# A change to a kernel

A Trainium2 kernel in Tile. Each change is traced through the code before it is run; then its result is given, and at the end why.

## The inputs

From the reference program:

~~~python
D_MODEL = 1024
BATCH = 1
SEQ = 256
DEPTH = 2
GRID_W = 64
EPS = 1e-6
NA_HEADS = 8
NA_HEAD_DIM = 64
NA_WIN_R = 8
NA_WIN_C = 16
NA_QCOLS = 16
NA_KCOLS = 2 * NA_WIN_C
GLA_HEADS = 4
GLA_DK = 64
GLA_DV = 128
GLA_GATE_RANK = 16
GLA_GATE_TAU = 16.0
GLA_CHUNK = 64
MLA_HEADS = 4
MLA_Q_RANK = 256
MLA_KV_RANK = 256
MLA_NOPE = 128
MLA_ROPE = 64
MLA_V = 128
MLA_QBLOCK = 128
ROPE_THETA = 10000.0
D_FF = 2816
N_BRANCH = 3
NA_W = NA_HEADS * NA_HEAD_DIM
GLA_QK_W = GLA_HEADS * GLA_DK
GLA_V_W = GLA_HEADS * GLA_DV
MLA_QK_HEAD = MLA_NOPE + MLA_ROPE
MLA_V_W = MLA_HEADS * MLA_V
IN_SPLITS = (NA_W, NA_W, NA_W,
             GLA_QK_W, GLA_QK_W, GLA_V_W, GLA_V_W, GLA_GATE_RANK, GLA_GATE_RANK,
             MLA_Q_RANK, MLA_KV_RANK, MLA_ROPE,
             N_BRANCH * D_MODEL)
D_IN = 6752
HEAD_DIM = 64
D_MIX = D_MODEL
FOX_HEADS = D_MIX // (4 * HEAD_DIM)
FOX_WIDTH = FOX_HEADS * HEAD_DIM
CONV_CH = D_MIX // 4
CONV_TAPS = 31
NSA_HEADS = D_MIX // (2 * HEAD_DIM)
def setup_inputs(seed=0):
    out = dict(first_inputs(seed))
    for name, value in second_inputs(seed + 1).items():
        if name != "x":
            out[name + "_2"] = value
    return out
def setup_inputs(seed=0):
    import zlib
    import numpy as np
    out = dict(_drawn_inputs(seed))
    spreads = {}
    factors = {'na_q_norm': 7.321,
     'na_k_norm': 7.357,
     'na_rpb': 3.915,
     'gla_gf_bias': 3.577,
     'gla_gb_bias': 3.606,
     'mla_cq_norm': 8.0,
     'mla_ckv_norm': 8.0,
     'mla_q_norm': 8.0,
     'mla_k_norm': 8.0,
     'norm_g_2': 6.583,
     'conv_b_2': 6.529,
     'conv_ln_g_2': 8.0,
     'conv_ln_b_2': 8.0,
     'cmp_pe_k_2': 8.0,
     'cmp_pe_v_2': 4.428,
     'final_g_2': 7.493,
     'gla_gb_up': 2.815}
    for name, (base, spread) in spreads.items():
        noise = np.random.default_rng([zlib.crc32(name.encode()), seed]).standard_normal(out[name].shape)
        drawn = base * np.exp(spread * noise) if base else spread * noise
        out[name] = jnp.asarray(drawn.astype(out[name].dtype))
    for name, factor in factors.items():
        out[name] = (out[name] * factor).astype(out[name].dtype)
    return out
~~~

## The kernel

This version passes the check below. Parts that the changes do not touch are left out, as marked.

~~~python
from contextlib import ExitStack
import numpy as np
import concourse.bass as bass
import concourse.tile as tile
from concourse import mybir
from concourse.masks import make_identity
F32 = mybir.dt.float32
F32R = mybir.dt.float32r
BF16 = mybir.dt.bfloat16
U32 = mybir.dt.uint32
AF = mybir.ActivationFunctionType
OP = mybir.AluOpType
AX = mybir.AxisListType
P = 128
T = 256
D = 1024
KD = 8
FF = 2816
NF = 22
W2CUT = ((0, 7), (7, 7), (14, 8))
EPS = 1e-6
NEG = -1e30
BIG = 3e38
UNITS = "a0 a1 a2 a3 f0 b0 f1 b1 b2 b3".split()
class Pack:
    def __init__(self):
        self.at, self.parts, self.n = {}, [], 0
    def add(self, name, a):
        a = np.asarray(a, np.float32).reshape(P, -1)
        self.at[name] = (self.n, self.n + a.shape[1])
        self.parts.append(a)
        self.n += a.shape[1]
    def array(self):
        return np.concatenate(self.parts, 1)
def chunks(v):
    return np.asarray(v).reshape(-1, P).T
def rows(v):
    v = np.asarray(v).reshape(1, -1)
    return np.broadcast_to(v, (P, v.shape[1]))
def constants():
# ... lines 41 to 54 left out
    c.add("window", np.where((ck >= c0) & (ck < c0 + 16), 0, np.float32(NEG)))
    def cs(half, theta, expo):
        inv = (theta ** (-expo)).astype(np.float32)
        ang = t.astype(np.float32)[:, None] * inv[None, :]
        ang = ang.astype(np.float64)
        f = lambda a: a.astype(np.float32).reshape(2, P, half).transpose(1, 0, 2)
        return f(np.cos(ang)), f(np.sin(ang))
    co, si = cs(32, 10000.0, np.arange(32) / 32)
# ... lines 63 to 69 left out
    e[:30] = np.tile(16 * np.arange(15) + 31, 2)
# ... lines 71 to 80 left out
def constants_2():
    c = Pack()
    i, h, t = np.arange(P), np.arange(4), np.arange(T)
    bd = np.broadcast_to((i[:, None] // 32 == h)[:, :, None], (P, 4, 64))
    c.add("bd", np.where(bd, 1.0, 0.0))
    tri = np.stack([((tb * P + i)[:, None] <= t[None, :]) for tb in range(2)], 1)
    c.add("cumT", np.where(tri, -1.0, 0.0))
    return c.array()
def masks_u32():
    i = np.arange(P)
    same = (i[:, None] // 64) == (i[None, :] // 64)
    r, q = i[:, None], i[None, :]
    return np.concatenate([same & (r <= q), same & (r > q)], 1).astype(np.uint32)
def lay(I):
    I = {k: np.asarray(v) for k, v in I.items()}
    A = {}
# ... lines 97 to 105 left out
    def aform(w, per):
        n = w.shape[1]
        return w.reshape(KD // per, per, P, n).transpose(0, 2, 1, 3).reshape(KD // per, P, per * n)
    def bform(w, per):
        k, m = w.shape[0] // P, w.shape[1] // P
        return w.reshape(k, P, m // per, per, P).transpose(2, 1, 3, 0, 4).reshape(m // per, P, per * k * P)
    def quarters(w):
        return w.reshape(2, 4, P, 4, 2, P).transpose(0, 3, 2, 4, 1, 5).reshape(2, 4, P, 1024)
    mA, mM, uq, ukv, mG, mB, mO, p1, up, rpb = ([] for _ in range(10))
    for l in range(2):
# ... lines 116 to 132 left out
        p.add("naq", np.tile(I["na_q_norm"][l], 2))
        p.add("nak", np.tile(I["na_k_norm"][l], 2))
# ... lines 135 to 192 left out
def fl(a):
    n = len(a.shape)
    return a if n == 2 else a.rearrange("p a b -> p (a b)" if n == 3 else "p a b c -> p (a b c)")
def cut(a, n):
    return a.rearrange("p (n d) -> p n d", n=n)
def wide(a, n):
    return a.unsqueeze(2).broadcast_to([a.shape[0], a.shape[1], n])
def over(a, n):
    return a.unsqueeze(1).broadcast_to([a.shape[0], n, a.shape[1]])
def tok(tb):
    return slice(tb * P, (tb + 1) * P)
class Kernel:
    LOOK = 2
    def __init__(s, es, tc, i, names):
        s.tc, s.nc, s.i, s.names = tc, tc.nc, i, names
        s.V, s.A, s.G, s.T = tc.nc.vector, tc.nc.scalar, tc.nc.gpsimd, tc.nc.tensor
        s.cp = es.enter_context(tc.tile_pool(name="cp", bufs=1))
        s.wp = es.enter_context(tc.tile_pool(name="wp", bufs=2))
        s.kp = es.enter_context(tc.tile_pool(name="kp", bufs=2))
        s.pd = es.enter_context(tc.tile_pool(name="pd", bufs=3, space=bass.MemoryType.PSUM))
        s.pa = es.enter_context(tc.tile_pool(name="pa", bufs=5, space=bass.MemoryType.PSUM))
        s.tasks, s.now, s.todo, s.there = [], 0, [], set()
    def C(s, name, shape, dt=F32):
        return s.cp.tile(shape, dt, tag=name, name=name)
    def W(s, tag, shape, dt=F32, bufs=2):
        return s.kp.tile(shape, dt, tag=tag, name=tag, bufs=bufs)
    def K2(s, name, shape, dt=F32):
        return s.kp.tile(shape, dt, tag="k2", name=name, bufs=12)
    def B4(s, name, shape, dt=F32):
        return s.kp.tile(shape, dt, tag="b4", name=name, bufs=13)
    def M2(s, name, shape, dt=F32):
        return s.kp.tile(shape, dt, tag="m2", name=name, bufs=5)
    def D(s):
        return s.pd.tile([P, 512], F32, tag="d", name="pd")
    def S(s):
        return s.pa.tile([P, 512], F32, tag="a", name="pa")
    def Y(s):
        return s.B4("yh", [P, 4, T], F32R), s.B4("yl", [P, 4, T], F32R)
    def stream(s, slabs):
        s.slabs, s.loaded, s.ready, s.pos = slabs, [], [], 0
    def fetch(s, between=(None,)):
# ... lines 234 to 237 left out
        raw = s.wp.tile([P, 1024], F32, tag="raw", name="raw", bufs=5)
# ... lines 239 to 245 left out
    def convert(s, n=1):
# ... lines 247 to 249 left out
        H = s.wp.tile([P, 1024], F32R, tag="H", name="H", bufs=3)
        L = s.wp.tile([P, 1024], F32R, tag="L", name="L", bufs=3)
        gs = gain() if gain else [None] * n
        w = cols // len(gs)
        def high(g, a):
            s.A.activation(H[:, a], raw[:, a], AF.Copy, **({} if g is None else {"scale": g}))
        def low(g, a):
            if g is None:
                s.V.tensor_tensor(L[:, a], raw[:, a], H[:, a].bitcast(F32), OP.subtract)
            else:
                s.V.scalar_tensor_tensor(L[:, a], raw[:, a], g, H[:, a].bitcast(F32), OP.mult, OP.subtract)
# ... lines 261 to 266 left out
    def flush(s):
        while s.todo:
            s.todo.pop(0)()
    def start(s, g, load):
        chunk = lambda k: s.nc.sync.dma_start(s.xT[:, k:k + 2], s.i["x"][:, k:k + 2])
        load()
        chunk(0)
# ... lines 274 to 286 left out
        for j in range(2):
            s.A.activation(q[j], fl(s.xT[:, 4 + 2 * j:6 + 2 * j]), AF.Square)
        s.V.tensor_tensor(q[0], q[0], q[1], OP.add)
        for j in range(2):
            s.V.tensor_tensor(s.ss, s.ss, q[0][:, j * T:(j + 1) * T], OP.add)
    def take(s, ahead=True):
        s.flush()
        r = s.ready.pop(0)
        if ahead:
            s.ahead()
        return r
    def ahead(s):
        s.fetch()
        s.convert()
    def spawn(s, gen, delay=2):
        t = [s.now + delay, gen]
        s.tasks.append(t)
        return t
    def tick(s):
        s.now += 1
        if s.todo:
            s.todo.pop(0)()
        for t in list(s.tasks):
            if t[0] <= s.now and t in s.tasks:
                s.step(t)
    def step(s, t):
        d = next(t[1], None)
        if d is None:
            s.tasks.remove(t)
        else:
            t[0] = s.now + d
    def begin(s, gen):
        t = s.spawn(gen)
        s.step(t)
        return t
    def until(s, *names):
        while not s.there.issuperset(names):
            yield 1
    def busy(s, ts):
        return any(t in s.tasks for t in ts)
    def need(s, ts):
        while s.busy(ts):
            s.tick()
    def mm3(s, out, lh, ll, rh, rl, start, stop):
        s.T.matmul(out, lh, rh, start=start, stop=False)
        s.T.matmul(out, lh, rl, start=False, stop=False)
        s.T.matmul(out, ll, rh, start=False, stop=stop)
    def split(s, h, l, src):
        s.A.activation(h, src, AF.Copy)
        s.V.tensor_tensor(l, src, h.bitcast(F32), OP.subtract)
    def rs(s, out, ss, n):
        s.G.tensor_scalar(out, ss, 1.0 / n, EPS, OP.mult, OP.add)
        s.G.tensor_tensor(out, out, s.mhalf[:, : out.shape[-1]], OP.pow)
    def trans(s, src, n, out=None):
        pt = s.S() if out is None else out
        for c in range(n):
            s.T.transpose(pt[:, tok(c)], src[:, tok(c)], s.ident)
        return pt
    def xn(s, k, g, sq=True):
        s.A.activation(s.xh[:, k], s.xT[:, k], AF.Copy, scale=g[:, k:k + 1])
        s.V.scalar_tensor_tensor(s.xl[:, k], s.xT[:, k], g[:, k:k + 1], s.xh[:, k].bitcast(F32), OP.mult, OP.subtract)
        if sq:
            s.xss(k)
    def xss(s, k):
        if k == 0:
            s.ss = s.W("ss", [P, T], bufs=1)
            s.G.tensor_tensor(s.ss, s.xT[:, k], s.xT[:, k], OP.mult)
        else:
            q = s.W("sq256", [P, T])
            s.G.tensor_tensor(q, s.xT[:, k], s.xT[:, k], OP.mult)
            s.G.tensor_tensor(s.ss, s.ss, q, OP.add)
    def stats(s, delay=4):
        ss = s.ss
        m, rb = s.m, s.rb = s.W("m", [P, 2]), s.W("rb", [P, T])
        def run():
            p = s.S()
            for tb in range(2):
                s.T.matmul(p[:, tb:tb + 1], ss[:, tok(tb)], s.ones[:, :1], start=True, stop=True)
            yield 1
            ms = s.W("ms", [P, 2])
            s.V.tensor_scalar(ms, p[:, :2], 1.0 / D, EPS, OP.mult, OP.add)
            s.G.tensor_tensor(m, ms, s.mhalf[:, :2], OP.pow)
            s.there.add("m")
            yield 1
            dg = s.W("dg", [P, 2, P], bufs=1)
            for tb in range(2):
                s.V.tensor_scalar(dg[:, tb], s.ident, m[:, tb:tb + 1], None, OP.mult)
            yield 1
            p = s.S()
            for tb in range(2):
                s.T.matmul(p[:, tok(tb)], s.ones, dg[:, tb], start=True, stop=True)
            yield 1
            s.A.activation(rb, p[:, :T], AF.Copy)
        s.there.discard("m")
        s.stat = s.spawn(run(), delay)
        return s.stat
    def group(s, cols, per, evac):
        ps = [s.D(), s.D()]
        for k0 in range(0, KD, per):
            H, L = s.take()
            for tb in range(2):
                o, t = ps[tb][:, :cols], tok(tb)
                for kk in range(per):
                    k, c = k0 + kk, slice(kk * cols, (kk + 1) * cols)
                    s.T.matmul(o, s.xh[:, k, t], H[:, c], start=(k == 0), stop=False)
                    s.T.matmul(o, s.xh[:, k, t], L[:, c], start=False, stop=False)
                    s.T.matmul(o, s.xl[:, k, t], H[:, c], start=False, stop=(k == KD - 1))
                if cols > 300 or tb:
                    s.tick()
                if k == KD - 1 and not tb:
                    ev = s.begin(evac(ps))
        return ev
    def col(s, out, nk, xh, xl, slab=None, at=0):
        H, L = slab or s.take()
        for k in range(nk):
            a = slice((at * nk + k) * P, (at * nk + k + 1) * P)
            s.mm3(out, H[:, a], L[:, a], xh(k), xl(k), k == 0, k == nk - 1)
            if k % 4 == 3:
                s.tick()
    def col2(s, late=False, p=None):
        p = s.D() if p is None else p
        if not late:
            for c in range(2):
                s.col(p[:, c * T:(c + 1) * T], KD, lambda k: s.xh[:, k], lambda k: s.xl[:, k])
            return p
        ws = [s.take(), s.take(False)]
        for ks in (range(6), range(6, KD)):
            for c, (H, L) in enumerate(ws):
                for k in ks:
                    a = tok(k)
                    s.mm3(p[:, c * T:(c + 1) * T], H[:, a], L[:, a], s.xh[:, k], s.xl[:, k], c + k == 0, c * k == KD - 1)
                    if k in (3, 7):
                        s.tick()
        s.ahead()
        return p
    def out_proj(s, scale, nextg, first, wait=lambda: None):
        ps = [s.D(), s.D(), s.D(), s.S()]
        for half in (first, 1 - first):
            if half != first:
                wait()
            for j in range(4):
                p, (H, L) = ps[j], s.take()
                for c in range(2):
                    for k in range(4):
                        a, o = tok(4 * c + k), p[:, c * T:(c + 1) * T]
                        s.mm3(o, H[:, a], L[:, a], s.mh[half][:, k], s.ml[half][:, k], half == first and c + k == 0, half != first and c * k == 3)
                    s.tick()
                if half == first:
                    continue
                if j < 3:
                    x = fl(s.xT[:, 2 * j:2 * j + 2])
                    s.V.scalar_tensor_tensor(x, p, scale, x, OP.mult, OP.add)
                    s.after(nextg, 2 * j, 2 * j + 1)
                    continue
                for c in range(2):
                    x = s.xT[:, 6 + c]
                    s.V.scalar_tensor_tensor(x, p[:, c * T:(c + 1) * T], scale, x, OP.mult, OP.add)
                for c in range(2):
                    nextg(6 + c)
    def after(s, f, a, b):
        def run():
            yield 1
            f(a)
            f(b)
        s.begin(run())
    def ffn(s, nextg, delay=4, late=True):
        s.stats(delay)
        gh = [s.B4("gh", [P, 4, T], F32R) for _ in range(6)]
        gl = [s.B4("gl", [P, 4, T], F32R) for _ in range(6)]
        s.gate = 0
        def gated(f, p):
            while s.busy([s.stat]) or s.now < s.gate:
                yield 1
            s.gate = s.now + 2
            t = s.K2("t256", [P, T])
            s.V.tensor_tensor(t, p[:, :T], s.rb, OP.mult)
            u = s.K2("u256", [P, T])
            s.A.activation(u, t, AF.Silu)
            yield 1
            w = s.K2("w256", [P, T])
            s.V.tensor_tensor(w, p[:, T:], u, OP.mult)
            yield from s.split_late(gh[f // 4][:, f % 4], gl[f // 4][:, f % 4], w)
        for f in range(NF):
            s.begin(gated(f, s.col2(late and f == 0, s.S() if f < 4 else None)))
        for m in range(KD):
            p = s.D()
            for k0, n in W2CUT:
                H, L = s.take()
                for kk in range(n):
                    k, a = k0 + kk, slice(kk * P, (kk + 1) * P)
                    s.mm3(p[:, :T], H[:, a], L[:, a], gh[k // 4][:, k % 4], gl[k // 4][:, k % 4], k == 0, k == NF - 1)
                    if kk in (3, n - 1):
                        s.tick()
            t = s.K2("t256", [P, T])
            s.V.tensor_tensor(t, p[:, :T], s.rb, OP.mult)
            s.V.scalar_tensor_tensor(s.xT[:, m], t, 0.5, s.xT[:, m], OP.mult, OP.add)
            nextg(m)
    def na_norm(s, g):
        def ev(ps):
            z, sq = ([s.K2(a, [P, 512]) for _ in range(2)] for a in ("z", "sq"))
            ss, r = s.W("ss16", [P, 16]), s.W("r16", [P, 16])
            for tb in range(2):
                s.A.activation(z[tb], ps[tb], AF.Copy, scale=s.m[:, tb:tb + 1])
                yield 1
            for tb in range(2):
                s.A.activation(sq[tb], z[tb], AF.Square)
                yield 2
            for tb in range(2):
                s.V.tensor_reduce(ss[:, 8 * tb:8 * tb + 8], cut(sq[tb], 8), AX.X, OP.add)
            s.rs(r, ss, 64)
            yield 4
            for tb in range(2):
                s.V.tensor_tensor(cut(z[tb], 8), cut(z[tb], 8), wide(r[:, 8 * tb:8 * tb + 8], 64), OP.mult)
            yield 1
            pt = [s.trans(z[tb], 4) for tb in range(2)]
            yield 1
            for tb in range(2):
                g(tb, cut(pt[tb], 4))
        return ev
    def na_k(s, l):
        gk = s.W("nag", [P, 1])
        s.V.tensor_scalar(gk, s.p1("naq"), s.p1("nak"), 0.125, OP.mult, OP.mult)
        def g(tb, pt):
            s.A.activation(s.kbd[0:64, :, 0, tok(tb)], pt[0:64], AF.Copy, scale=gk[0:64])
            s.V.tensor_scalar(s.kbd[64:128, :, 1, tok(tb)], pt[64:128], gk[64:128], None, OP.mult)
        return s.group(512, 2, s.na_norm(g))
    def na_q(s, l):
        s.na_qT = s.B4("na_qT", [P, 4, T])
        def g(tb, pt):
            s.A.activation(s.na_qT[:, :, tok(tb)], pt, AF.Copy)
        return s.group(512, 2, s.na_norm(g))
    def scaled(s, dst, name):
        def ev(ps):
            for tb in range(2):
                s.A.activation(dst[:, tb], ps[tb], AF.Copy, scale=s.m[:, tb:tb + 1])
                yield 2
            s.there.add(name)
        return ev
    def na_bias(s, l, pair):
        bias = s.W("nab", [P, 768]).rearrange("p (h r c) -> p h r c", h=2, r=6)
        s.nc.gpsimd.dma_start(bias.rearrange("p h r c -> p (h r c)"), s.i["rpb"][l, pair])
        for h in range(2):
            s.G.tensor_tensor(bias[:, h], bias[:, h], over(s.c("window"), 6), OP.add)
        return bias
    def heads_t(s, Ps):
        pts = []
        for h in range(2):
            pt = s.S()
            for kb in range(2):
                for tb in range(2):
                    s.T.transpose(pt[:, tok(2 * kb + tb)], Ps[tb][:, h, tok(kb)], s.ident)
            pts.append(pt)
        return pts
    def evac_t(s, pts, w=512, long=False):
        if long:
            b = s.B4("ptl", [P, 2, 512])
            ts = [b[:, 0], b[:, 1]]
        else:
            ts = [s.K2("pt", [P, 512]) for _ in range(2)]
        s.A.activation(ts[0][:, :w], pts[0][:, :w], AF.Copy)
        s.V.tensor_copy(ts[1][:, :w], pts[1][:, :w])
        return ts
    def na_pair(s, l, pair, bias, y):
        ps = [s.S(), s.S()]
        for tb in range(2):
            s.T.matmul(ps[tb], s.na_qT[:, pair, tok(tb)], fl(s.kbd[:, pair]), start=True, stop=True)
        yield 2
        Ps = yield from s.weights(ps, (T, T), lambda tb, h: fl(bias[:, h, 2 - 2 * tb:6 - 2 * tb]))
        yield 2
        pts = s.heads_t(Ps)
        yield 1
        PT = s.evac_t(pts)
        yield 3
        o = s.S()
        for kb in range(2):
            for h in range(2):
                hd = 2 * pair + h
                s.T.matmul(o[h * 64:(h + 1) * 64, :T], s.na_v[:, kb, hd * 64:(hd + 1) * 64], PT[h][:, kb * T:(kb + 1) * T], start=(kb == 0), stop=(kb == 1))
        yield 2
        s.split(y[0][:, pair], y[1][:, pair], o[:, :T])
    def weights(s, ps, ws, bias, gates=None, act=False):
        sts, es, scs = [], [], []
        for tb in range(2):
            w, sc, st = ws[tb], s.K2("sc", [P, 2, T]), s.W("st", [P, 4], bufs=8)
            for h in range(2):
                s.V.tensor_tensor_reduce(sc[:, h, :w], ps[tb][:, h * w:(h + 1) * w], bias(tb, h), -1.0, BIG, OP.add, OP.min, st[:, h:h + 1])
# ... lines 573 to 575 left out
        for tb in range(2):
            w, e, st = ws[tb], s.K2("pe", [P, 2, T]), sts[tb]
            for h in range(2):
                s.A.activation(e[:, h, :w], scs[tb][:, h, :w], AF.Exp, scale=-1.0, bias=st[:, h:h + 1], accum_out=st[:, 2 + h:3 + h])
            es.append(e)
        yield 2
        yield from s.normalise(es, sts, ws, gates, act)
        return es
    def normalise(s, es, sts, ws, gates=None, act=False):
# ... lines 585 to 590 left out
        for tb in range(2):
            for h in range(2):
                e, r = es[tb][:, h, :ws[tb]], sts[tb][:, 2 + h:3 + h]
                if act or h == 0:
                    s.A.activation(e, e, AF.Copy, scale=r)
                else:
                    s.V.tensor_scalar(e, e, r, None, OP.mult)
# ... lines 598 to 610 left out
    def mla_c(s, l):
        s.cTh, s.cTl = s.B4("cTh", [P, 4, T], F32R), s.B4("cTl", [P, 4, T], F32R)
        def ev(ps):
            z, sq = ([s.K2(a, [P, 512]) for _ in range(2)] for a in ("z", "sq"))
            ss, r = s.W("ss16", [P, 16]), s.W("r16", [P, 16])
            for tb in range(2):
                s.A.activation(z[tb], ps[tb], AF.Copy, scale=s.m[:, tb:tb + 1])
                for j in range(2):
                    a = slice(j * T, (j + 1) * T)
# ... lines 620 to 631 left out
    def misc(s, l):
        p = s.D()
        s.col(p[:, :T], KD, lambda k: s.xh[:, k], lambda k: s.xl[:, k])
        s.misc_sb = s.W("misc", [P, T], bufs=1)
        s.V.tensor_tensor(s.misc_sb, p[:, :T], s.rb, OP.mult)
    def rope(s, e, out, x, n, C, Sn, tb):
        t, u = s.K2("rot", [P, 4, 64]), s.K2("rot2", [P, 4, 64])
        e.tensor_tensor(t[:, :n], x, over(C[:, tb], n), OP.mult)
        e.tensor_tensor(u[:, :n, 0:32], x[:, :, 32:64], over(Sn[:, tb, 0:32], n), OP.mult)
        e.tensor_tensor(u[:, :n, 32:64], x[:, :, 0:32], over(Sn[:, tb, 32:64], n), OP.mult)
        e.tensor_tensor(out, t[:, :n], u[:, :n], OP.add)
# ... lines 643 to 675 left out
    def mla_up(s, l):
# ... lines 677 to 680 left out
        def up(ps, n, k0):
            H, L = s.take()
            for tb in range(2):
                for k in range(2):
                    c = slice(k * n, (k + 1) * n)
                    s.T.matmul(ps[tb], s.cTh[:, k0 + k, tok(tb)], H[:, c], start=(k == 0), stop=False)
                    s.T.matmul(ps[tb], s.cTh[:, k0 + k, tok(tb)], L[:, c], start=False, stop=False)
                    s.T.matmul(ps[tb], s.cTl[:, k0 + k, tok(tb)], H[:, c], start=False, stop=(k == 1))
                s.tick()
        def r_ev(pr):
            s.A.activation(fl(zr), pr, AF.Copy)
            yield 5
            s.A.activation(fl(sr), fl(zr), AF.Square)
# ... lines 694 to 715 left out
        def k_ev(tb, pn):
# ... lines 717 to 731 left out
            yield 3
            s.A.activation(s.knT[:, :, tok(tb)], cut(pt, 4), AF.Copy, scale=s.mgk)
            p3 = cut(pu[:, :T], 2)
            s.V.tensor_copy(s.rbd[0:64, :, 0, tok(tb)], p3[0:64])
# ... lines 736 to 738 left out
        up([pr[:, :T], pr[:, T:]], 256, 0)
        s.begin(r_ev(pr))
        ps = [s.D(), s.D()]
        up(ps, 512, 0)
        for tb in range(2):
            r.append(s.begin(q_ev(tb, ps[tb])))
        ps = [s.D(), s.D()]
        up(ps, 512, 2)
# ... lines 747 to 750 left out
        for tb in range(2):
            r.append(s.begin(k_ev(tb, ps[tb])))
        return r
    def mla_pair(s, l, pair, y):
# ... lines 755 to 765 left out
        PT = s.evac_t(pts)
# ... lines 767 to 774 left out
    def gla_qk(s, l):
        s.qd, s.kd = s.B4("qd", [P, 2, 4, 2, 64]), s.B4("kd", [P, 2, 4, 2, 64])
        m8 = s.W("m8", [P, 2])
        s.V.tensor_scalar(m8, s.m, 0.125, None, OP.mult)
        def qk(ps):
            for tb in range(2):
                q = ps[tb].rearrange("p (a h d) -> p a h d", a=2, h=4).unsqueeze(3).broadcast_to([P, 2, 4, 2, 64])
                s.A.activation(s.qd[:, tb], q[:, 0], AF.Copy, scale=m8[:, tb:tb + 1])
                s.V.tensor_scalar(s.kd[:, tb], q[:, 1], s.m[:, tb:tb + 1], None, OP.mult)
                yield 2
        s.group(512, 2, qk)
    def gla_vr(s, l):
        s.gv, s.sg = s.B4("gv", [P, 2, 512]), s.B4("sg", [P, 2, 512])
        def r(ps):
            z, h = ([s.K2(a, [P, 512]) for _ in range(2)] for a in ("z", "th"))
            for tb in range(2):
                s.A.activation(z[tb], ps[tb], AF.Copy, scale=s.m[:, tb:tb + 1])
                yield 2
            for tb in range(2):
                s.A.activation(h[tb], z[tb], AF.Tanh, scale=0.5)
            yield 2
            for tb in range(2):
                s.V.scalar_tensor_tensor(s.sg[:, tb], h[tb], 1.0, z[tb], OP.add, OP.mult)
# ... lines 798 to 820 left out
    def gla(s, l, y, group):
# ... lines 822 to 825 left out
        def decays(tb):
# ... lines 827 to 835 left out
            s.A.activation(E, pb, AF.Exp)
            s.A.activation(En, pb, AF.Exp, scale=-1.0)
            s.A.activation(ec, pe, AF.Exp)
            Et = E.rearrange("p (h c t) -> p h c t", h=4, c=2)
# ... lines 840 to 848 left out
        for tb in range(2):
            d.append(s.begin(decays(tb)))
            yield 4
        while s.busy(d):
            yield 2
        st = [s.B4("gst", [P, 2, 4, P]) for _ in range(2)]
        S = lambda h: st[h // 2][:, h % 2]
# ... lines 856 to 859 left out
        def states(hp):
            U = [s.S(), s.S()]
            for h in range(2):
                for c in range(4):
                    half, tb, hh = c % 2, c // 2, 2 * hp + h
                    r = (f, b)[half]
                    s.T.matmul(U[half][:, tok(h * 2 + tb)], kend[r, tb, hh].rearrange("p r d -> p (r d)"), s.gv[r, tb, tok(hh)], start=True, stop=True)
            yield 2
            for h in range(2):
                u = lambda c, r: U[c % 2][r, tok(h * 2 + c // 2)]
                X = S(2 * hp + h)
# ... lines 871 to 877 left out
        def intra(tb):
            pf, pb = s.S(), s.S()
            for h in range(4):
                s.T.matmul(pf[:, tok(h)], ke[f, tb, h], qe[f, tb, h], start=True, stop=True)
                s.T.matmul(pb[:, tok(h)], ke[b, tb, h], qe[b, tb, h], start=True, stop=True)
            yield 2
            s.V.copy_predicated(s.at[:, tb], over(s.msk[:, :P], 4), cut(pf, 4))
            s.V.copy_predicated(s.at[:, tb], over(s.msk[:, P:], 4), cut(pb, 4))
        d = []
        for x in (states(0), intra(0), states(1), intra(1)):
            d.append(s.begin(x))
            yield 2
        while s.busy(d):
            yield 2
        def result(tb):
            o = s.S()
            for h in range(4):
                s.T.matmul(o[:, tok(h)], s.at[:, tb, h], s.gv[:, tb, tok(h)], start=True, stop=False)
                for half in range(2):
                    r = (f, b)[half]
                    s.T.matmul(o[r, tok(h)], qe[:, tb, h, r], S(h)[:, 2 * tb + half], start=False, stop=True)
            yield 2
            sq, t, n = (s.K2(a, [P, 512]) for a in ("sq", "t", "n"))
# ... lines 901 to 912 left out
        for tb in range(2):
            group.append(s.begin(result(tb)))
            yield 2
    def gates(s):
        p = s.col2()
        h = s.M2("gate", [P, 512])
        z = s.K2("z", [P, 512])
        s.V.tensor_tensor(cut(z, 2), cut(p, 2), over(s.rb, 2), OP.mult)
        s.A.activation(h, z, AF.Tanh, scale=0.5)
        return h
    def branch(s, b, y, tasks):
        for half in range(2):
            gs = [s.gates(), s.gates()]
            s.need(tasks)
            for c2 in range(2):
                p, w = s.D(), s.take()
                for c in range(2):
                    s.col(p[:, c * T:(c + 1) * T], 4, lambda k: y[0][:, k], lambda k: y[1][:, k], w, c)
                mx = s.mixed[half][:, c2 * 512:(c2 + 1) * 512]
                if b == 0:
                    s.V.scalar_tensor_tensor(mx, gs[c2], 1.0, p, OP.add, OP.mult)
                    continue
                t = s.K2("t", [P, 512])
                s.V.scalar_tensor_tensor(t, gs[c2], 1.0, p, OP.add, OP.mult)
                if b == 1:
                    s.G.tensor_tensor(mx, mx, t, OP.add)
                else:
                    s.V.tensor_tensor(mx, mx, t, OP.add)
                    a = slice(2 * c2, 2 * c2 + 2)
                    s.begin(s.split_late(fl(s.mh[half][:, a]), fl(s.ml[half][:, a]), mx))
    def split_late(s, h, l, src):
        yield 1
        s.A.activation(h, src, AF.Copy)
        yield 1
        s.V.tensor_tensor(l, src, h.bitcast(F32), OP.subtract)
    def mix(s, l, nextg):
        s.big = s.W("big", [P, 1024], bufs=1)
        s.nc.gpsimd.dma_start(s.big, s.i["up"][l])
        s.stats()
        tc_ = s.mla_c(l)
        s.misc(l)
# ... lines 954 to 962 left out
        def launch():
# ... lines 964 to 967 left out
            for p in range(2):
                g_mla.append(s.begin(s.mla_pair(l, p, y_mla)))
                yield 5
            while "na" not in ready or s.busy(na):
                yield 2
            y_na.extend(s.Y())
            b = s.na_bias(l, 0)
            for p in range(4):
                g_na.append(s.begin(s.na_pair(l, p, b, y_na)))
                if p < 3:
                    b = s.na_bias(l, p + 1)
                yield 4
            while "g" not in ready or s.busy([t_g]):
                yield 2
            yield 3
# ... lines 983 to 997 left out
        s.branch(2, y_gla, Live(lambda: [lt] + g_gla))
        s.out_proj(0.5, nextg, 0)
    def silu2(s, out, name):
        p = s.col2()
        z, h = s.K2("z", [P, 512]), s.K2("th", [P, 512])
        def run():
            s.V.tensor_tensor(cut(z, 2), cut(p, 2), over(s.rb, 2), OP.mult)
            s.A.activation(h, z, AF.Tanh, scale=0.5)
            yield 4
            s.V.scalar_tensor_tensor(out, h, 1.0, z, OP.add, OP.mult)
            s.there.add(name)
        s.there.discard(name)
        return s.begin(run())
    def glu(s, l):
        pa, pb = s.col2(True), s.col2()
        z, h, a = (s.K2(n, [P, 512]) for n in ("z", "th", "a"))
        s.cwh = s.W("cwh", [P, 62], bufs=1)
        s.G.tensor_scalar(s.cwh, s.p2("cw"), 0.5, None, OP.mult)
        s.V.tensor_tensor(cut(z, 2), cut(pb, 2), over(s.rb, 2), OP.mult)
        s.A.activation(h, z, AF.Tanh, scale=0.5)
        s.V.tensor_tensor(cut(a, 2), cut(pa, 2), over(s.rb, 2), OP.mult)
        s.V.scalar_tensor_tensor(s.ypad[:, :, 30:], cut(h, 2), 1.0, cut(a, 2), OP.add, OP.mult)
    def conv(s, l):
        acc = cut(s.W("nab", [P, 768])[:, :512], 2)
        for j in range(62):
# ... lines 1023 to 1026 left out
            else:
                s.V.scalar_tensor_tensor(acc[:, c], y, w, acc[:, c], OP.mult, OP.add)
            if j > 46 or j % 2:
                yield 1
        yield 2
# ... lines 1032 to 1055 left out
        for c in range(2):
            s.A.activation(ch(z, c), ch(pt, c), AF.Identity, scale=s.p2("lg")[:, c:c + 1], bias=s.p2("lb")[:, c:c + 1])
        s.A.activation(h, z, AF.Tanh, scale=0.5)
        yield 5
        s.V.scalar_tensor_tensor(z, h, 1.0, z, OP.add, OP.mult)
        s.cvh, s.cvl = s.K2("cvh", [P, 2, T], F32R), s.K2("cvl", [P, 2, T], F32R)
        yield from s.split_late(fl(s.cvh), fl(s.cvl), z)
    def conv_out(s, l):
        p, w = s.D(), s.take()
        for c in range(2):
            s.col(p[:, c * T:(c + 1) * T], 2, lambda k: s.cvh[:, k], lambda k: s.cvl[:, k], w, c)
        s.tick()
        y = s.K2("z", [P, 512])
        s.V.scalar_tensor_tensor(y, p, 0.25, fl(s.cg), OP.mult, OP.mult)
        return s.begin(s.split_late(fl(s.mh[1][:, 2:4]), fl(s.ml[1][:, 2:4]), y))
    def rope2(s, x, n, co, si, w=P):
        t, u = s.W("r2t", [P, 8, 16]), s.W("r2u", [P, 8, 16])
        b = lambda a: over(a[:w], n)
        s.G.tensor_tensor(t[:w, :n], x[:, :, 0:16], b(co), OP.mult)
        s.G.tensor_tensor(u[:w, :n, 0:8], x[:, :, 8:16], b(si[:, 0:8]), OP.mult)
        s.G.tensor_tensor(u[:w, :n, 8:16], x[:, :, 0:8], b(si[:, 8:16]), OP.mult)
        s.G.tensor_tensor(x[:, :, 0:16], t[:w, :n], u[:w, :n], OP.add)
    def cs2(s, tb):
        return tuple(s.c(a)[:, tb * 16:(tb + 1) * 16] for a in ("cos2", "sin2"))
    def nsa_k(s, l):
        s.lf, s.gs, u = s.W("lf", [P, 2, 4]), s.W("gs", [P, 2, 24]), s.W("fu", [P, 2, 4])
        def ev(ps):
            ks = []
            yield from s.until("m")
            for tb in range(2):
                m = s.m[:, tb:tb + 1]
                k = s.K2("nk", [P, 4, 64])
                s.A.activation(fl(k), ps[tb][:, :T], AF.Copy, scale=m)
                s.V.scalar_tensor_tensor(u[:, tb], ps[tb][:, 256:260], m, s.p2("foxb"), OP.mult, OP.add)
                s.V.tensor_scalar(s.gs[:, tb], ps[tb][:, 260:284], m, None, OP.mult)
                s.rope2(k, 4, *s.cs2(tb))
                ks.append(k)
                yield 2
            s.A.activation(fl(s.gs), fl(s.gs), AF.Tanh, scale=0.5)
            s.V.tensor_scalar(fl(s.gs), fl(s.gs), 0.5, 0.5, OP.mult, OP.add)
            yield 2
# ... lines 1097 to 1112 left out
    def nsa_q(s, l):
# ... lines 1114 to 1116 left out
        def ev(ps):
            q = [s.K2("nq", [P, 8, 64]) for _ in range(2)]
            for tb in range(2):
                s.A.activation(fl(q[tb]), ps[tb], AF.Copy, scale=m8[:, tb:tb + 1])
                s.rope2(q[tb], 8, *s.cs2(tb))
                yield 1
            yield 2
            pt = [s.trans(fl(q[tb]), 4) for tb in range(2)]
            yield 1
            for tb in range(2):
                s.A.activation(s.nqT[:, :, tok(tb)], cut(pt[tb], 4), AF.Copy)
        return s.group(512, 2, ev)
    def cmp_in(s, l):
# ... lines 1130 to 1133 left out
        for j, nm in enumerate("kv"):
            s.G.tensor_copy(b[:, j, 480:496], s.p2("pe" + nm))
        def run():
            while s.busy([s.stat]):
                yield 1
            for g in range(2):
                r = slice(g * 64, (g + 1) * 64)
                for h in range(2):
                    a = slice(16 * h, 16 * h + 240)
                    s.V.tensor_tensor(b[h * 64:(h + 1) * 64, :, g * 240:(g + 1) * 240], p[r, :, a], over(s.rb[r, a], 2), OP.mult)
                yield 1
        return s.begin(run())
    def cmp_hidden(s, l):
        raw = []
        def load(j):
            r = s.wp.tile([P, 1024], F32, tag="raw", name="raw", bufs=5)
            s.nc.sync.dma_start(r, s.i["cw"][l, j])
            raw.append(r)
# ... lines 1152 to 1205 left out
    def cmp_heads(s, tb):
        ps = s.S()
        for pair in range(4):
            s.T.matmul(ps[:, pair * 64:(pair + 1) * 64], s.nqT[:, pair, tok(tb)], s.kcz[:, pair // 2], start=True, stop=True)
        yield 2
        c = lambda nm: over(cut(s.c(nm), 2)[:, tb], 8)
        sc, st = s.K2("csc", [P, 256]), s.W("cst8", [P, 2, 8])
        s3 = cut(sc, 8)
        s.V.tensor_tensor(s3, cut(ps[:, :256], 8), c("cmpadd"), OP.add)
        s.V.tensor_reduce(st[:, 0], s3, AX.X, OP.max)
        s.G.tensor_tensor(s3, s3, wide(st[:, 0], 32), OP.subtract)
        yield 2
        s.A.activation(sc, sc, AF.Exp)
        s.G.tensor_tensor(s3, s3, c("cmpmul"), OP.mult)
        yield 5
        s.V.tensor_reduce(st[:, 1], s3, AX.X, OP.add)
        s.V.tensor_scalar(st[:, 1], st[:, 1], 1e-30, None, OP.max)
        s.V.reciprocal(st[:, 1], st[:, 1])
        s.V.tensor_tensor(st[:, 1], st[:, 1], cut(s.gs[:, tb], 8)[:, :, 0], OP.mult)
        s.V.tensor_tensor(s3, s3, wide(st[:, 1], 32), OP.mult)
        yield 1
        pt = s.trans(sc, 2)
        yield 1
        s.A.activation(s.pcT[:, :, tok(tb)], cut(pt[:, :T], 2), AF.Copy)
    def fox_qk(s, l):
        s.fqT = s.M2("fqT", [P, 2, T])
        p = s.col2()
        s.V.scalar_tensor_tensor(s.fqT, cut(p, 2), 0.125, over(s.rb, 2), OP.mult, OP.mult)
        p = cut(s.col2(), 2)
        for h in range(2):
            r = slice(h * 64, (h + 1) * 64)
            s.V.tensor_tensor(s.rbd[r, :, h], p[r], over(s.rb[r], 2), OP.mult)
    def fox_bias(s, l):
        cum = cut(s.big[:, 512:], 2)
        s.fb0, s.fb1 = s.W("nab", [P, 768])[:, :512].rearrange("p (h t) -> p h t", h=4), s.B4("fb1", [P, 4, T])
        pq = s.S()
        s.T.matmul(pq[:, 0:4], cum[:, 0, 0:P], s.lf[:, 0], start=True, stop=True)
        s.T.matmul(pq[:, 4:8], cum[:, 0, P:T], s.lf[:, 0], start=True, stop=False)
        s.T.matmul(pq[:, 4:8], cum[:, 1, P:T], s.lf[:, 1], start=False, stop=True)
        lb = s.B4("lb", [P, 2, 4, P])
        s.G.tensor_copy(lb, s.lf.unsqueeze(3).broadcast_to([P, 2, 4, P]))
        yield 4
        cq = s.W("cq", [P, 2, 4])
        s.V.tensor_copy(fl(cq), pq[:, :8])
        for hp in range(2):
            pc = s.S()
            for h in range(2):
                hh, o = 2 * hp + h, h * T
                s.T.matmul(pc[:, o:o + T], lb[:, 0, hh], cum[:, 0], start=True, stop=False)
                s.T.matmul(pc[:, o + P:o + T], lb[:, 1, hh], cum[:, 1, P:T], start=False, stop=True)
            yield 2
            for h in range(2):
                hh, o = 2 * hp + h, h * T
                s.V.scalar_tensor_tensor(s.fb0[:, hh], pc[:, o:o + P], cq[:, 0, hh:hh + 1], s.c("causal")[:, P:T], OP.subtract, OP.add)
                s.V.scalar_tensor_tensor(s.fb1[:, hh], pc[:, o:o + T], cq[:, 1, hh:hh + 1], s.c("causal"), OP.subtract, OP.add)
    def causal_t(s, es):
        pts = []
        for h in range(2):
            pt = s.S()
            s.T.transpose(pt[:, 0:P], es[0][:, h, 0:P], s.ident)
            s.T.transpose(pt[:, P:T], es[1][:, h, 0:P], s.ident)
            s.T.transpose(pt[:, T:T + P], es[1][:, h, P:T], s.ident)
            pts.append(pt)
        return pts
    def fox_pair(s, l, pair):
        ws = (P, T)
        ps = [s.S(), s.S()]
        for tb in range(2):
            s.T.matmul(ps[tb][:, :2 * ws[tb]], s.fqT[:, pair, tok(tb)], s.rbd[:, pair, :, :ws[tb]], start=True, stop=True)
        yield 1
        es = yield from s.weights(ps, ws, lambda tb, h: (s.fb1 if tb else s.fb0)[:, 2 * pair + h], act=True)
        yield 2
        pts = s.causal_t(es)
        yield 1
        ts = s.evac_t(pts, 384)
        yield 1
        yield from s.until("nv", "fg")
        y = s.S()
        for kb in range(2):
            for h in range(2):
                hd = 2 * pair + h
                s.T.matmul(y[h * 64:(h + 1) * 64, kb * P:T], s.nv[:, kb, hd * 64:(hd + 1) * 64], ts[h][:, kb * T:kb * P + T], start=(kb == 0), stop=(kb == 1))
        yield 1
        z = s.K2("z", [P, T])
        s.V.scalar_tensor_tensor(z, y[:, :T], 0.5, s.fg[:, pair], OP.mult, OP.mult)
        yield from s.split_late(s.mh[0][:, pair], s.ml[0][:, pair], z)
    def nsa_pair(s, l, pair, br, kept):
        g, ws = pair // 2, (P, T)
        ps = [s.S(), s.S()]
        for tb in range(2):
            s.T.matmul(ps[tb][:, :2 * ws[tb]], s.nqT[:, pair, tok(tb)], s.kbd[:, 2 * br + g, :, :ws[tb]], start=True, stop=True)
        yield 2
        gates = [cut(s.gs[:, tb], 8)[:, 2 * pair:2 * pair + 2, 1 + br] for tb in range(2)]
        es = yield from s.weights(ps, ws, lambda tb, h: s.c("causal")[:, P - tb * P:], gates, True)
        yield 1
        pts = s.causal_t(es)
        yield 2
        kept[(pair, br)] = s.evac_t(pts, 384, br == 0)
        yield 1
        if br == 0:
            return
        while len(s.pc) < 2 or s.busy(s.pc):
            yield 1
        yield from s.until("nv", "ng%d" % (pair // 2))
        y = s.S()
        a = (pair % 2) * P
        s.T.matmul(y[:, :T], s.vbd[:, g].rearrange("p h d -> p (h d)")[:, a:a + P], s.pcT[:, g], start=True, stop=False)
        for b in range(2):
            ts = kept.pop((pair, b))
            for kb in range(2):
                for h in range(2):
                    v = s.nv[:, kb, 256 + b * P + g * 64:256 + b * P + (g + 1) * 64]
                    s.T.matmul(y[h * 64:(h + 1) * 64, kb * P:T], v, ts[h][:, kb * T:kb * P + T], start=False, stop=(b + kb == 2))
        yield 5
        z = s.K2("z", [P, T])
        s.V.scalar_tensor_tensor(z, y[:, :T], 0.5, s.ng[:, pair], OP.mult, OP.mult)
        yield from s.split_late(s.mh[pair // 2][:, 2 - 2 * (pair // 2) + pair % 2], s.ml[pair // 2][:, 2 - 2 * (pair // 2) + pair % 2], z)
    def hybrid(s, l, nextg):
        s.big = s.W("big", [P, 1024], bufs=1)
        s.nc.gpsimd.dma_start(s.big, s.i["w2"][l])
        s.stats()
        s.pc, ready, kept, units = [], [], {}, {}
        s.there -= {"fg", "cg", "ng0", "ng1", "nv"}
        s.glu(l)
        tv = s.spawn(s.conv(l), 2)
        ti = s.cmp_in(l)
        t_k = s.nsa_k(l)
        s.need([ti])
        t_c = s.begin(s.cmp_hidden(l))
        t_q = s.nsa_q(l)
        s.mh = [s.B4("mh", [P, 4, T], F32R) for _ in range(2)]
        s.ml = [s.B4("ml", [P, 4, T], F32R) for _ in range(2)]
        def launch():
            while s.busy([t_k]):
                yield 1
            b = s.begin(s.fox_bias(l))
            while s.busy([t_q]):
                yield 1
            for u in UNITS:
                pair = int(u[1])
                while u[0] == "f" and ("fox" not in ready or s.busy([b])):
                    yield 1
                units[u] = s.begin(s.fox_pair(l, pair) if u[0] == "f" else s.nsa_pair(l, pair, "ab".index(u[0]), kept))
                yield 3
        def compressed():
            while s.busy([t_q, t_c]):
                yield 1
            for tb in range(2):
                s.pc.append(s.begin(s.cmp_heads(tb)))
                yield 3
        lt = s.spawn(launch())
        s.spawn(compressed())
        s.fox_qk(l)
        ready.append("fox")
        s.fg, s.cg = s.M2("fg", [P, 2, T]), s.M2("cg", [P, 2, T])
        s.nv = s.B4("nv", [P, 2, 512])
        s.ng = s.B4("ng", [P, 4, T])
        s.silu2(fl(s.fg), "fg")
        s.group(512, 2, s.scaled(s.nv, "nv"))
        tc_ = s.silu2(fl(s.cg), "cg")
        s.silu2(fl(s.ng[:, 0:2]), "ng0")
        s.silu2(fl(s.ng[:, 2:4]), "ng1")
        s.need([tv, tc_])
        units["c"] = s.conv_out(l)
        def done(*us):
            while not all(u in units for u in us) or s.busy([units[u] for u in us]):
                s.tick()
        done("f0", "f1", "b0", "b1")
        s.out_proj(1.0, nextg, 0, lambda: done(*UNITS, "c"))
    def last(s, k):
        if k == 0:
            s.xg, s.sq = [s.B4("xg", [P, 4, T]) for _ in range(2)], s.K2("sqf", [P, 2, T])
        if k < 4:
            s.xss(k)
        elif k < 6:
            q = s.K2("sqf", [P, T])
            s.A.activation(q, s.xT[:, k], AF.Square)
            s.V.tensor_tensor(s.ss, s.ss, q, OP.add)
        else:
            s.A.activation(s.sq[:, k - 6], s.xT[:, k], AF.Square)
            if k == 6:
                return
            s.A.activation(s.xg[1][:, 2], s.xT[:, 6], AF.Copy, scale=s.p2("gf")[:, 6:7])
        s.A.activation(s.xg[k // 4][:, k % 4], s.xT[:, k], AF.Copy, scale=s.p2("gf")[:, k:k + 1])
    def final(s, out):
        r = [s.D(), s.D(), s.S(), s.S()]
        def turn(*ks):
            for k in ks:
                for tb in range(2):
                    s.T.transpose(r[2 * (k // 4) + tb][:, tok(k % 4)], s.xg[k // 4][:, k % 4, tok(tb)], s.ident)
        p = [s.D(), s.S()]
        def total(j, a):
            for tb in range(2):
                s.T.matmul(p[tb][:, :1], a[:, tok(tb)], s.ones[:, :1], start=(j == 0), stop=(j == 2))
        turn(*range(4))
        total(0, s.ss)
        turn(4, 5)
        total(1, s.sq[:, 0])
        total(2, s.sq[:, 1])
        turn(6, 7)
        m = s.W("m", [P, 2])
        for tb in range(2):
            s.V.tensor_scalar(m[:, tb:tb + 1], p[tb][:, :1], 1.0 / D, EPS, OP.mult, OP.add)
        s.G.tensor_tensor(m, m, s.mhalf[:, :2], OP.pow)
        for j in range(4):
            h, tb = divmod(j, 2)
            o = s.K2("o", [P, 512])
            if tb:
                s.A.activation(o, r[j], AF.Copy, scale=m[:, tb:tb + 1])
            else:
                s.V.tensor_scalar(o, r[j], m[:, tb:tb + 1], None, OP.mult)
            (s.nc.scalar if j == 3 else s.nc.sync).dma_start(out[tok(tb), h * 512:(h + 1) * 512], o)
class Live:
    def __init__(s, f):
        s.f = f
    def __iter__(s):
        return iter(s.f())
def setup(s):
    nc, i = s.nc, s.i
    s.xT = s.C("xT", [P, KD, T])
    s.xh, s.xl = s.C("xh", [P, KD, T], F32R), s.C("xl", [P, KD, T], F32R)
    s.ident = s.C("ident", [P, P])
    make_identity(nc, s.ident)
    s.ones = s.C("ones", [P, P])
    nc.gpsimd.memset(s.ones, 1.0)
    s.one = s.ones[:, :1]
    s.mhalf = s.C("mhalf", [P, 16])
    nc.gpsimd.memset(s.mhalf, -0.5)
    s.A.activation(s.W("ms", [P, 2]), s.mhalf[:, :2], AF.Silu)
def setup_late(s):
    nc, i = s.nc, s.i
    cst = s.C("cst", [P, i["cst"].shape[1]])
    s.c = lambda n: cst[:, s.names["_cst"][n][0]:s.names["_cst"][n][1]]
    s.msk = s.C("msk", [P, 2 * P], U32)
    s.kbd = s.C("kbd", [P, 4, 2, T])
    s.rbd = s.C("rbd", [P, 2, 2, T])
    s.zero = s.C("zero", [P, 1084])
    s.at = s.zero[:, :1024].rearrange("p (b h t) -> p b h t", b=2, h=4)
    s.kcz = s.C("kcz", [P, 2, 64])
    nc.gpsimd.dma_start(cst, i["cst"])
    yield 2
# ... lines 1447 to 1450 left out
def setup_2(s):
    s.ypad, s.hTd = cut(s.zero[:, :572], 2), s.zero[:, 572:].rearrange("p (c g h n) -> p c g h n", c=2, g=2, h=4)
    s.nc.gpsimd.memset(s.zero, 0.0)
def emit(tc, i, out, names):
    with ExitStack() as es:
# ... lines 1456 to 1458 left out
        def col(b, l, n):
            a, e = names["_p%d" % (b + 1)][n]
            return prm[b][l][:, a:e]
        def load(b, l, q=s.nc.gpsimd):
            n = "p%d" % (b + 1)
            prm[b][l] = s.W("prm", [P, max(i["p1"].shape[2], i["p2"].shape[2])])[:, :i[n].shape[2]]
            q.dma_start(prm[b][l], i[n][l])
        slabs = []
        add = lambda src, cols, gain=None: slabs.append((src, cols, gain))
        def ffn_slabs(j):
            for f in range(2 * NF):
                add(i["f13"][j, f], 1024)
            for m in range(KD):
                for k, n in W2CUT:
                    add(i["f2"][j, m][:, k * P:(k + n) * P], n * P)
        for l in range(2):
# ... lines 1475 to 1486 left out
            for b in range(3):
                G = lambda h: [add(i["mG"][l, (2, 0, 1)[b], 4 * h + j], 1024) for j in range(4)]
# ... lines 1489 to 1496 left out
        for l in range(2):
            B = lambda a, b: [add(i["hB"][l, j], 1024) for j in range(a, b)]
# ... lines 1499 to 1502 left out
            A = lambda g: [add(i["hA"][l, g, j], 1024) for j in range(4)]
# ... lines 1504 to 1516 left out
        s.start(lambda: col(0, 0, "g_ffn1"), lambda: load(0, 0, s.nc.sync))
        late = setup_late(s)
        next(late)
        s.spawn(late, 8)
        for l in range(2):
            s.p1 = lambda n: col(0, l, n)
            s.hg = s.W("hg", [P, 1])
            s.V.tensor_scalar(s.hg, s.p1("gla"), 0.5, None, OP.mult)
            s.ffn(lambda m: s.xn(m, s.p1("g_mix")), *((6, False) if l == 0 else ()))
            s.mix(l, lambda m: s.xn(m, s.p1("g_ffn2")))
            nb, nl = (0, 1) if l == 0 else (1, 0)
            if nb:
                setup_2(s)
            load(nb, nl)
            s.ffn(lambda m: s.xn(m, col(nb, nl, "g" if nb else "g_ffn1")))
        for l in range(2):
            s.p2 = lambda n: col(1, l, n)
# ... lines 1534 to 1537 left out
OUT = (T, D)
def final(r):
    return r.reshape(1, T, D)
def kernel(**inputs):
    import concourse.bacc as bacc
    from concourse.bass_utils import run_bass_kernel_spmd
    A = lay(inputs)
    names = {k: v for k, v in A.items() if k[0] == "_"}
    A = {k: v for k, v in A.items() if k[0] != "_"}
    nc = bacc.Bacc("TRN2", target_bir_lowering=False, num_devices=1)
    dram = lambda n, shape, dt, kind: nc.dram_tensor(n, shape, dt, kind=kind).ap()
# ... lines 1549 to 1555 left out
~~~

## The check

Each version is built for the chip and then run in the instruction-level simulator with its race detector on. The run must end, and the outputs must be finite and agree with the reference within bounds. A version can fail by a data race, a semaphore race, a deadlock, NaN or inf, wrong values, a read of memory that it has not written, or a refusal by the build. The simulator fills memory that was never written with NaN and refuses most reads of bytes that still belong to an earlier tile. Tile gives a tile its slot at its first write; tiles of one tag take their slots in the order in which the code first writes them, while other ready work may be reordered; a deadlock over slots is found when the kernel is built.

## Change 1, to the kernel above

~~~diff
--- before.py
+++ after.py
@@ -430,26 +430,17 @@
                     for k in range(4):
                         a, o = tok(4 * c + k), p[:, c * T:(c + 1) * T]
                         s.mm3(o, H[:, a], L[:, a], s.mh[half][:, k], s.ml[half][:, k], half == first and c + k == 0, half != first and c * k == 3)
-                    s.tick()
+                    if half == first or c == 0:
+                        s.tick()
                 if half == first:
                     continue
-                if j < 3:
-                    x = fl(s.xT[:, 2 * j:2 * j + 2])
-                    s.V.scalar_tensor_tensor(x, p, scale, x, OP.mult, OP.add)
-                    s.after(nextg, 2 * j, 2 * j + 1)
-                    continue
                 for c in range(2):
-                    x = s.xT[:, 6 + c]
+                    x = s.xT[:, 2 * j + c]
                     s.V.scalar_tensor_tensor(x, p[:, c * T:(c + 1) * T], scale, x, OP.mult, OP.add)
                 for c in range(2):
-                    nextg(6 + c)
-    def after(s, f, a, b):
-        def run():
-            yield 1
-            f(a)
-            f(b)
-        s.begin(run())
-    def ffn(s, nextg, delay=4, late=True):
+                    nextg(2 * j + c)
+                s.tick()
+    def ffn(s, nextg, delay=6, late=True):
         s.stats(delay)
         gh = [s.B4("gh", [P, 4, T], F32R) for _ in range(6)]
         gl = [s.B4("gl", [P, 4, T], F32R) for _ in range(6)]
@@ -1323,7 +1314,7 @@
     def hybrid(s, l, nextg):
         s.big = s.W("big", [P, 1024], bufs=1)
         s.nc.gpsimd.dma_start(s.big, s.i["w2"][l])
-        s.stats()
+        s.stats(6)
         s.pc, ready, kept, units = [], [], {}, {}
         s.there -= {"fg", "cg", "ng0", "ng1", "nv"}
         s.glu(l)
~~~

### Trace

1. Hunks in order.
   - `out_proj`, tick: in the second half, the tick after c = 1 moves behind the evacuation. The first half is unchanged. This touches task timing only.
   - `out_proj`, evacuation: j = 0..2 now evacuate in two 256-column pieces instead of one `[P, 512]` piece, and `nextg(2*j + c)` is called at once. This touches `ps[j]`, `xT`, `xh`, `xl` and `ss`.
   - `after` is deleted.
   - `ffn` default `delay` goes from 4 to 6. This touches the stats task, tags "m", "rb", "dg", "ms", and PSUM tag "a".
   - `hybrid`: `s.stats()`, default 4, becomes `s.stats(6)`.

2. Indices of the new evacuation. For j = 0, c = 0, 1 the code updates `xT[:, 0]` and `xT[:, 1]` from `p[:, 0:256]` and `p[:, 256:512]`. For j = 2 it updates chunks 4 and 5, and for j = 3 chunks 6 and 7. The old view `fl(s.xT[:, 2j:2j+2])` covered the same columns against the same `p` columns, so the arithmetic is unchanged. One tensor input is PSUM and one is SBUF on VectorE. That respects the limit of one PSUM tensor input, and the shapes are `[P, T]` on both sides.

3. Are all matmuls of `p` written before its evacuation? Both c loops run before the `for c in range(2)` evacuation, with k = 0..3 each. The stop flag `half != first and c * k == 3` is set at c = 1, k = 3 only. The read comes after it in code and Tile orders it. The c = 0 start flag also covers the whole bank, as before. Closed by the unchanged `mm3` line.

4. Does the immediate `nextg` spoil `xh` or `ss`? Chunk order remains 0..7. `xss(0)` still creates `s.ss` first and later chunks add to it. `xn` writes `xh[:, k]`, while out_proj's matmuls read only `H`, `L`, `mh` and `ml`. In `hybrid`, all `xh` readers on printed lines are issued before `out_proj`. For `last`, k = 6 comes before k = 7, as the branch on `k == 6` expects. Closed.

5. Do `mh` and `ml` still get their values in time? For mix, the last `split_late` begins near the end of `branch` and needs two ticks. The first half of `out_proj` still gives 4 × 2 = 8 ticks because `half == first` keeps them. In the second half each j still gives two ticks, one after c = 0 and one at the end. Closed. The only uses of `after` on printed lines were in `out_proj`.

6. `ffn` with delay 6: does any consumer read `rb` too early? Let the tick at the `stats` call be 0. The task is spawned for tick 6. Its parts run as follows:
   - tick 6: sum matmuls
   - tick 7: `m`
   - tick 8: `dg`
   - tick 9: broadcast matmuls
   - tick 10: `s.A.activation(rb, p[:, :T], AF.Copy)`

   The consumer `gated` has `while s.busy([s.stat]) or s.now < s.gate: yield 1`, so it waits for the task to leave the list. No early read occurs.

7. PSUM slots in that case. Each `col2` gives 4 ticks, late or not: late ticks at k = 3 and k = 7 for each of two c, and the other form ticks at k % 4 == 3 twice per column. The tag "a" order is f0, f1, stats p (tick 6), f2 (after tick 8), stats p2 (tick 9), f3 (after tick 12). Before f3 that is five tiles in five slots. f3 can take the first stats slot, whose reader `ms` was issued at tick 7. f0's reader appears at about tick 10 or 11. The D tiles start only at f = 4, tick 16. No cycle appears.

8. `hybrid` with `s.stats(6)`: who waits for `rb` here? `stats` does `m, rb = s.m, s.rb = s.W("m", ...), s.W("rb", [P, T])`, so `s.rb` names a new, unwritten tile at once. Its sole writer is part five of the task. `hybrid` then calls `s.glu(l)` directly.

9. Ticks in `glu`. First is `pa, pb = s.col2(True), s.col2()`.
   - Late form, `range(6)`: c = 0 k = 3 is tick 1, c = 1 k = 3 is tick 2.
   - Late form, `range(6, 8)`: c = 0 k = 7 is tick 3, c = 1 k = 7 is tick 4.
   - Normal form: c = 0 k = 3, 7 are ticks 5 and 6, and c = 1 k = 3, 7 are ticks 7 and 8.

   `take` calls `flush` and `ahead`, and their printed parts never advance `now`. `fetch` and `convert` are partly left out.

10. Before the change, the task started at tick 4: sums at 4, `m` at 5, `dg` at 6, broadcast at 7, and `rb` at 8. Tick 8 is the final tick of the second `col2`, so `rb` is written exactly before `glu` continues. This agrees with the passing version and leaves zero spare ticks.

11. After the change, the parts in ticks 6, 7 and 8 are sums, `m` and `dg`. The second `col2` returns at tick 8. The next lines have no `busy`, `need` or `until`:
   - `s.G.tensor_scalar(s.cwh, ...)`
   - `s.V.tensor_tensor(cut(z, 2), cut(pb, 2), over(s.rb, 2), OP.mult)`

   The broadcast matmuls and the write of `rb` are due at ticks 9 and 10, which come only in later calls. The multiply is therefore traced as a read of the new `rb` tile before any write of it.

12. Could reordering rescue it? Tile derives dependencies from the order in which instructions are traced. Here the later activation is a write after a read, so it cannot supply the value. The tag "rb" has two slots, but a new tile gets its slot at first write, so the read has no data of its own behind it: never-written bytes or an earlier tile's. The second read, for `cut(a, 2)`, has the same fault. Whether a builder check meets it as a refusal is not shown; its nature is a read of an unwritten tile.

13. Do the other hybrid consumers matter? `nsa_k` has `s.until("m")`, and `cmp_in` waits on `s.busy([s.stat])`. Both are guarded, and only `glu` relies on the tick count. `mix` keeps `s.stats()` with 4, so it is untouched.

14. Weighing. The out_proj rewrite and the ffn delay close. The hybrid delay is a fault on every schedule, because it is set by traced order rather than by engine timing. A deadlock or a refusal at build is a lesser possibility for the same read. The forecast is a read of `rb` in `glu` before it is written.

Verdict before the run: it reads memory that it has not written, or goes out of bounds (chance of passing: 3 in 100).

### Result

The version read memory that it had not written, or went out of bounds.

~~~text
RuntimeError: Attempt to read data for sbuf tensor rb_15188 (id: 2126) accessed memory that's potentially conflicting with
  - rb_9963 (line 218, 
~~~

## Trying a fix

Steps 11 and 12 found this fault. Tile rb_15188 (id 2126) is the one `glu` reads unwritten; rb_9963 is the earlier tile whose bytes the read may hit. Line 218 belongs to rb_9963's entry, where the message is cut. `glu` needs a wait on `s.stat`.

~~~diff
--- before.py
+++ after.py
@@ -1002,4 +1002,5 @@
     def glu(s, l):
         pa, pb = s.col2(True), s.col2()
+        s.need([s.stat])
         z, h, a = (s.K2(n, [P, 512]) for n in ("z", "th", "a"))
         s.cwh = s.W("cwh", [P, 62], bufs=1)
~~~

`need` supplies ticks 9 and 10, so the broadcast and the write of `rb` are traced before both reads, while `s.stats(6)` stays. The statistics task needs one "a" tile more and does not depend on evacuating `pa` or `pb`, so the wait ends. Tasks still listed and queued conversions may run two ticks earlier relative to later matmuls. A left-out caller of the deleted `after`, or a slot order in left-out lines, remains a small risk. Chance of passing: 90 in 100.

The patched version passed the check.

The run confirms that waiting for `s.stat` before the reads cures the fault, with `s.stats(6)` kept; it was not run on a chip. The patch gives up two ticks that pass with no matmul of `glu` between them. `misc` reads `s.rb` without a wait too, guarded by its tick count alone on the printed lines, and could take the same `need`. The forecast's `after` and slot-order risks were guesses at left-out lines.

## Why change 1 failed

The deciding rule is that Tile orders conflicting accesses as the code issues them and gives a slot at first write; the part about the slot comes from the stated check. Before the change, the unguarded read in `glu` was protected only by the tick count of delay 4. A chip would be harmed too, by the code: the multiply would take its scales from old bytes, not from this call's statistics (not run).

The trace in hindsight. The forecast was right, and by the real cause. Steps 9 to 11 decided it, and they hold. The result settles two doubts of step 12: the read met bytes that may belong to an earlier tile, and the fault appeared as a refused read rather than a build refusal. Step 9 rested partly on the left-out lines of `fetch` and `convert`; the result agrees with its count. The patched version keeps the rewritten `out_proj`, the `ffn` delay of 6 and the `hybrid` delay of 6. It passed the check, which supports steps 2 to 7 for the simulator only.

To carry over. When a change delays a tick-driven task, count the ticks from its spawn to every read of its result that has no `busy`, `need` or `until`, for each caller separately: here `gated` waits for the task and `glu`, before the repair, does not.
